# A change to a kernel

A Trainium2 kernel in raw Bass. Each change is traced through the code before it is run; then its result is given, and at the end why.

## The inputs

From the reference program:

~~~python
D_MODEL = 1024
BATCH = 1
SEQ = 512
DEPTH = 2
DEC_BATCH = 8
DEC_SEQ = 4
PAST_LEN = 256
PAGE_SIZE = 128
N_A = DEPTH // 2
N_B = DEPTH - N_A
RWKV_HEAD = 64
RWKV_H = D_MODEL // RWKV_HEAD
LORA_DECAY = 64
LORA_A = 64
LORA_V = 32
LORA_G = 160
GN_EPS = 64e-5
N_HEADS = 16
HEAD_DIM = 64
N_KV = 4
GROUP = N_HEADS // N_KV
CMP_STRIDE = 16
CMP_LEN = 2 * CMP_STRIDE
CMP_HID = 2 * HEAD_DIM
SEL_BLOCK = 64
N_SEL = 16
WINDOW = 512
Q_BLOCK = 64
QROW_BUDGET = 256
D_FF = 2816
RMS_EPS = 1e-6
NEG_INF = -1e30
FORCED_SCORE = 1e4
kernel_name = 'yoco_rwkv7_nsa_macaron_step'
RWKV_PARAMS = ('rw_mu', 'rw_w_rkv', 'rw_w0', 'rw_w1', 'rw_w2', 'rw_a0', 'rw_a1', 'rw_a2',
               'rw_g1', 'rw_g2', 'rw_k_k', 'rw_k_a', 'rw_r_k', 'rw_lnx_w', 'rw_lnx_b', 'rw_w_o')
~~~

The reference program's inputs, by name, type and shape:

~~~text
x_prompt: float32 [1, 512, 1024]
x_sample: float32 [8, 4, 1024]
cache_cs: float32 [20, 128, 4, 4, 64]
cache_win: float32 [8, 256, 2, 4, 64]
state_shift: float32 [1, 8, 1024]
state_wkv: float32 [1, 8, 16, 64, 64]
page_table: int32 [8, 2]
norm_g: float32 [2, 3, 1024]
ffn_w_in: float32 [2, 2, 1024, 5632]
ffn_w_out: float32 [2, 2, 2816, 1024]
rw_mu: float32 [1, 6, 1024]
rw_w_rkv: float32 [1, 3, 1024, 1024]
rw_w0: float32 [1, 1024]
rw_w1: float32 [1, 1024, 64]
rw_w2: float32 [1, 64, 1024]
rw_a0: float32 [1, 1024]
rw_a1: float32 [1, 1024, 64]
rw_a2: float32 [1, 64, 1024]
rw_g1: float32 [1, 1024, 160]
rw_g2: float32 [1, 160, 1024]
rw_k_k: float32 [1, 1024]
rw_k_a: float32 [1, 1024]
rw_r_k: float32 [1, 16, 64]
rw_lnx_w: float32 [1, 1024]
rw_lnx_b: float32 [1, 1024]
rw_w_o: float32 [1, 1024, 1024]
rw_v0: float32 [0, 1024]
rw_v1: float32 [0, 1024, 32]
rw_v2: float32 [0, 32, 1024]
kv_norm_g: float32 [1024]
kv_w: float32 [1024, 1536]
cmp_pos: float32 [2, 32, 64]
cmp_w1: float32 [2, 2048, 128]
cmp_w2: float32 [2, 128, 64]
b_w_in: float32 [1, 1024, 1072]
b_w_o: float32 [1, 1024, 1024]
final_g: float32 [1024]
~~~

## The kernel

This version passes the check below. Parts that the changes do not touch are left out, as marked.

~~~python
import math
from contextlib import ExitStack
import numpy as np
import concourse.bass as bass
from concourse import mybir
F32 = mybir.dt.float32
F32R = mybir.dt.float32r
I32 = mybir.dt.int32
ALU = mybir.AluOpType
ACT = mybir.ActivationFunctionType
AX = mybir.AxisListType.X
P = 128
D = 1024
DT = D // P
SEQ, DEC_B, DEC_T = 512, 8, 4
TOK = SEQ + DEC_B * DEC_T
# ... lines 17 to 19 left out
FTA = 12
FTB = FT - FTA
NH, HD, NKV = 16, 64, 4
PAST, PAGE = 256, 128
NPG = PAST // PAGE
CH = 64
NCMP = SEQ // 16
# ... lines 27 to 31 left out
SLOT = DT * TOK
# ... lines 33 to 37 left out
HH = 3 * SLOT
HL = HH + FTA * TOK
# ... lines 40 to 57 left out
VTOK = KEYS + 4 * TOK
ATAB = VTOK + 2560
KSLC_C, VSLC_C, VWIN_C = XH, XH + 4096, XR
QT = XR + SLOT
ATT = QT + SLOT
SBUF, PTB0 = ATT, ATT + 3168
# ... lines 64 to 82 left out
C_ID, C_ONE, C_BLK, C_HSEL, C_RESET = 0, 128, 256, 384, 512
# ... lines 84 to 93 left out
T_D0, T_DC, T_DH, T_DD = 0, 512, 640, 640 + 1280
T_PT2 = T_DD + 1024
LEVELS_P, LEVELS_D = (2, 4, 8, 16, 32), (2,)
def head_of(i, par):
    return (2 * (i // 4) + par) * 4 + i % 4
SLOPES = [float(np.exp2(np.float32(-8.0 * (h + 1) / NH))) for h in range(NH)]
def constants():
# ... lines 101 to 108 left out
    c[:, C_HSEL:C_HSEL + DT * NH] = hs.reshape(P, -1)
# ... lines 110 to 117 left out
    for n, m in enumerate(mp):
# ... lines 119 to 123 left out
    for n, m in enumerate(md):
# ... lines 125 to 127 left out
    expand = np.zeros((NH, DT, P), np.float32)
    for h in range(NH):
# ... lines 130 to 132 left out
    att = np.zeros((P, T_PT2), np.float32)
    att[:, T_D0:T_D0 + SEQ] = np.where(d0 <= 0, d0, NEG)
    dc = (16 * np.arange(NCMP)[None, None, :] + 31) - (P * np.arange(4)[None, :, None] + p[:, :, None])
    att[:, T_DC:T_DC + P] = np.where(dc <= 0, dc, NEG).reshape(P, P)
    j, h, tt = np.arange(P) // 64, (np.arange(P) % 64) // DEC_T, np.arange(P) % DEC_T
    slope = np.array(SLOPES, np.float32)[h][:, None]
# ... lines 139 to 150 left out
    att[:, T_DD:T_DD + 768] = dd.reshape(P, 768)
    att[:, T_DD + 768:T_DD + 1024] = (np.arange(PAST)[None, :] - pos) * slope
    valid = (np.arange(P) >= 31).astype(np.float32)[:, None]
    return c, expand.reshape(NH, D), att, valid
class Steps:
    def __init__(self, engine, sem):
        self.engine, self.sem, self.n = engine, sem, 0
# ... lines 158 to 161 left out
    def wait(self, n=None):
        self.engine.wait_ge(self.sem, self.n if n is None else n)
def program(nc, I, O):
    with ExitStack() as ctx:
# ... lines 166 to 170 left out
        arena = sb("arena", [P, ARENA])
# ... lines 172 to 177 left out
        hh, hl = split_at("hh", HH, FTA, TOK), split_at("hl", HL, FTA, TOK)
# ... lines 179 to 186 left out
        pst = ctx.enter_context(nc.psum_tensor("banks", [P, 8, 512], F32))
        def ar(off, *shape, p0=0, p1=P):
            n = 1
            for x in shape:
                n *= x
            v = arena[p0:p1, off:off + n]
            if len(shape) == 2:
                v = v.rearrange("p (a b) -> p a b", a=shape[0])
            elif len(shape) == 3:
                v = v.rearrange("p (a b c) -> p a b c", a=shape[0], b=shape[1])
            elif len(shape) == 4:
                v = v.rearrange("p (a b c d) -> p a b c d", a=shape[0], b=shape[1], c=shape[2])
            return v
        hT, xn = ar(H0, DT, TOK), ar(XN, DT, TOK)
        xr = ar(XR, DT, TOK)
        ident = const[:, C_ID:C_ID + P]
        ones = const[:, C_ONE:C_ONE + P]
        blk = const[:, C_BLK:C_BLK + P]
        hsel = const[:, C_HSEL:C_HSEL + DT * NH].rearrange("p (f h) -> p f h", f=DT)
# ... lines 206 to 218 left out
        w_w2, w_a2 = ar(LORA + 2304, D, p1=64), ar(LORA + 3328, D, p1=64)
        gs = ar(GS, 2, TOK)
        shift0 = ar(SHIFT0, DT, DEC_B)
        w_g2a, w_g2b = ar(G2, D), ar(G2 + 1024, D, p1=32)
        expand = ar(G2 + 1024, D, p0=32, p1=48)
        bc = ar(BC, TOK, p0=32, p1=48)
# ... lines 225 to 229 left out
        um = ar(CHB + 7 * 1024, 2, 2, 512, p1=32)
# ... lines 231 to 237 left out
        cpos = ar(CSM + 1280, 2, 32, p1=64)
        cw2 = ar(CSM + 1344, 2, HD)
        cred = ar(CSM + 1472, 2, P, p1=64)
        ctmp = ar(CSM + 1728, 32, P, p1=64)
        kcmp = ar(TAIL, 2, 160)
        vcmp_p, vcmp_d = ar(TAIL + 320, 256, p1=32), ar(TAIL + 576, 256)
        v_slc, v_win, v_new = ar(VTOK, 4, 256), ar(VTOK + 1024, 4, 256), ar(VTOK + 2048, 2, 256, p1=32)
# ... lines 245 to 251 stand in the diff
        gT = ar(ATT + 384, TOK, p1=48)
        gS = ar(ATT + 384 + TOK, 48, p1=32)
        qbd = sg[:].rearrange("p a b -> p (a b)")[:, 0:1024]\
            .rearrange("p (x b r) -> p x b r", x=2, b=DEC_B)
        landed = [sem("slot0_landed"), sem("slot1_landed")]
        multiplied = [sem("slot0_multiplied"), sem("slot1_multiplied")]
        taken = [sem("set0_taken"), sem("set1_taken")]
        w_hi = [sem("slot0_high"), sem("slot1_high")]
        w_split = [sem("slot0_split"), sem("slot1_split")]
        gate_done = [sem("gate0_done"), sem("gate1_done")]
# ... lines 262 to 289 left out
        table_in, caches_in, vwin_in, att_in = sem("table_in"), sem("caches_in"), sem("vwin_in"), sem("att_in")
        vt_mm, vt_ev = sem("vt_mm"), sem("vt_ev")
        gate_w_in, gate_mm, gate_sig, gate_tr, gates_done, gates_d_out, gates_d_in = (
            sem("gate_w_in"), sem("gate_mm"), sem("gate_sig"), sem("gate_tr"), sem("gates_done"),
            sem("gates_d_out"), sem("gates_d_in"))
        bias_ready, gates_s = sem("bias_ready"), sem("gates_s")
        score_mm, score_taken, negmax, exp_done, p_ready = (
            sem("score_mm"), sem("score_taken"), sem("negmax"), sem("exp_done"), sem("p_ready"))
        turned, turn_taken, o_mm, o_taken = sem("turned"), sem("turn_taken"), sem("o_mm"), sem("o_taken")
# ... lines 299 to 304 left out
        def _(sp):
            def stream(name, src):
                k0, n, _ = STAGES[name]
                with sp.Fori(0, n) as i:
                    for s in range(2):
                        sp.wait_ge(multiplied[s], i + k0)
                        sp.dma_start(raw[:, s, :], src[bass.ds(2 * i + s, 1)].rearrange("o p c -> p (o c)"))\
                            .then_inc(landed[s], 16)
            def stream_split(name, src, c0=0):
                k0, n, ks = STAGES[name]
                cols = cols_of(name)
                with sp.Fori(0, n) as i:
                    for s in range(2):
                        sp.wait_ge(w_split[s], i + ks)
                        sp.dma_start(raw[:, s, 0:cols],
                                     src[bass.ds(2 * i + s, 1)].rearrange("o p c -> p (o c)")[:, c0:c0 + cols])\
# ... lines 321 to 353 left out
        def _(pe):
# ... lines 355 to 367 left out
            def times(bank, s, tile, ah, al, start, stop):
                w = slice(tile * P, (tile + 1) * P)
                for wt, a, first, last in ((wh, ah, start, False), (wh, al, False, False), (wl, ah, False, stop)):
                    for half in range(2):
                        ins = mm(pst[:, bank + half, 0:HALF], wt[:, s, w], a[:, half * HALF:(half + 1) * HALF],
# ... lines 373 to 528 left out
            for u in range(5):
# ... lines 530 to 555 left out
                if u < 4:
                    for q in range(2):
                        t0 = u * P + 64 * q
                        turns = 2 * u + q
                        pe.wait_ge(st_ready, turns + 1)
# ... lines 561 to 568 left out
                        pe.wait_ge(pe_order, turns + 1)
# ... lines 570 to 608 left out
                else:
# ... lines 610 to 626 left out
                    for ft in range(DT):
                        last = pe.transpose(buf[0:32, ft * P:(ft + 1) * P], y0[:, ft, 0, :], ident)
# ... lines 629 to 631 left out
                    for h in range(NH):
# ... lines 633 to 638 left out
                    for h in range(NH):
# ... lines 640 to 716 left out
            for n, (src, tl) in enumerate([(8, t) for t in range(4)] + [(10, t) for t in range(4)]
# ... lines 718 to 722 left out
                for p in range(2):
                    last = pe.transpose(pst[0:m, b, p * P:(p + 1) * P], kvT[:, src + p, tl * P:tl * P + m],
                                        ident)
# ... lines 726 to 741 left out
            for tl in range(5):
                m = P if tl < 4 else 32
                last = pe.transpose(pst[0:m, 2, tl * 48:tl * 48 + 48], gT[:, tl * P:tl * P + m],
                                    ident[0:48, 0:48])
# ... lines 746 to 748 left out
            def scores(e):
                i, p, qt = e // 8, e // 4 % 2, e % 4
                f = slice(64 * p, 64 * p + 64)
                nk = P * (qt + 1)
                q = qT[f, i, qt * P:(qt + 1) * P]
                if e >= 2:
                    pe.wait_ge(score_taken, 3 * (e - 1))
                mm(pst[:, 2 * (e % 2), 0:nk], q, kslc[f, i // 4, 0:nk], start=True, stop=True)
                mm(pst[:, 2 * (e % 2) + 1, 0:nk], q, kwin[f, i // 4, 0:nk], start=True, stop=True)
# ... lines 758 to 784 stand in the diff
                    mm(out, v_slc[:, x, c], pt[:, x, :], start=(x == 0), stop=False)
                for x in range(qt + 1):
# ... lines 787 to 799 stand in the diff
            pe.wait_ge(o_taken, 16)
            for u in range(4):
                ee = E + u
                pe.wait_ge(score_taken, 3 * E + 2 * u)
                for j in range(2):
                    b = 2 * u + j
                    r = slice(64 * j, 64 * j + 64)
                    for out, src in ((pst[r, 0, 0:128], lambda x: kcmp[:, x, 32:160]),
# ... lines 808 to 810 left out
                                      lambda x: kslc_c[:, 2 * b:2 * b + 2, x, :]),
                                     (pst[r, 1, 256:512], lambda x: kwin_c[:, b, x, :])):
                        for x in range(2):
                            last = mm(out, qbd[:, x, b, :], src(x), start=(x == 0), stop=(x == 1))
                last.then_inc(score_mm, 1)
# ... lines 816 to 823 stand in the diff
                    b = 2 * u + j
                    for x in range(2):
                        c, rows = slice(x * P, (x + 1) * P), slice(64 * j + 32 * x, 64 * j + 32 * x + 32)
                        o = (b * 2 + x) * 32
                        out = pst[:, 5, o:o + 32]
                        mm(out, vcmp_d[:, c], pt[:, 0, rows], start=True, stop=False)
                        for pg in range(NPG):
                            mm(out, vslc_c[:, 2 * b + pg, c], pt[:, 1 + pg, rows], start=False, stop=False)
                            mm(out, vwin_c[:, 2 * b + pg, c], pt[:, 3 + pg, rows], start=False, stop=False)
                        mm(out, v_new[:, 0, c], pt[0:32, 5, rows], start=False, stop=False)
                        last = mm(out, v_new[:, 1, c], pt[0:32, 6, rows], start=False, stop=True)
                last.then_inc(o_mm, 1)
            pe.wait_ge(o_taken, 20)
# ... lines 837 to 841 left out
        def _(act):
            def split(name, i, s):
# ... lines 844 to 847 left out
                act.activation(wh[:, s, 0:cols], raw[:, s, 0:cols], ACT.Copy).then_inc(w_hi[s], 1)
# ... lines 849 to 871 left out
            def norm(n, splits):
                act.wait_ge(sum_done, n + 1)
                act.activation(halves(sg[:, 0, :]), bank2(0), ACT.Sqrt, bias=eps[:], scale=1.0 / D)\
                   .then_inc(root_done, 1)
                if splits is not None:
                    for ft in range(DT):
                        act.wait_ge(xr_done, splits * DT + ft + 1)
                        act.activation(xh[:, ft, :], xr[:, ft, :], ACT.Copy).then_inc(xh_done, 1)
            def ffn(f, n, following=None):
                def hidden(name, before):
                    k0 = STAGES[name][0]
                    def finish(i, s):
# ... lines 884 to 887 left out
                        act.activation(hh[:, bass.ds(2 * i + s, 1), :].rearrange("p o c -> p (o c)"),
                                       sg[:, s, :], ACT.Copy).then_inc(hid_hi[s], 1)
# ... lines 890 to 918 left out
            for n, (fn, out) in enumerate(((ACT.Tanh, sg[0:64, 0, :]), (ACT.Copy, sg[0:64, 1, :]),
# ... lines 920 to 926 left out
            for ft in range(DT):
                e = ft % 2
                act.wait_ge(lw_mm, ft + 1)
                act.activation(halves(sigw[:, ft, :]), bank2(4 * e), ACT.Sigmoid, bias=par(Q_W0, ft))\
                   .then_inc(lw_sig, 1)
                act.activation(halves(a_t[:, ft, :]), bank2(4 * e + 2), ACT.Sigmoid, bias=par(Q_A0, ft))\
                   .then_inc(lw_sig, 1)
            k0, pairs, _ = STAGES["v"]
            for n in range(2 * pairs):
                s = n % 2
                act.wait_ge(multiplied[s], k0 + n // 2 + 1)
                for m in range(2):
                    ins = act.activation(halves(t_v[:, 2 * n + m, :]), bank2(4 * s + 2 * m), ACT.Copy)
                ins.then_inc(taken[s], 1)
            k0 = STAGES["rk"][0]
            for m in range(DT):
# ... lines 943 to 951 left out
                act.activation(halves(KR), bank2(2), ACT.Copy)
                act.activation(halves(RR), bank2(0), ACT.Copy).then_inc(taken[s], 1)
# ... lines 954 to 956 left out
            act.activation(halves(bc), pst[32:48, 6:8, 0:HALF], ACT.Copy).then_inc(bonus_done, 1)
# ... lines 958 to 960 left out
            for u in range(5):
                n = P if u < 4 else 32
                levels = LEVELS_P if u < 4 else LEVELS_D
                for b, dst in ((0, V_), (1, B_), (2, K_)):
                    act.activation(dst[0:n], flat(empty(b)[0:n]), ACT.Copy).then_inc(emptied[b], 1)
                skip(3, 0, 1, 2, 3)
                for x in range(len(levels)):
                    if u < 4:
                        act.activation(PP, flat(empty(0)), ACT.Copy).then_inc(emptied[0], 1)
                    else:
                        src = flat(empty(0)[0:32]).rearrange("p (a c) -> p a c", a=NH)[:, :, 0:32]
                        act.activation(PP[0:32].rearrange("p (a c) -> p a c", a=NH)[:, :, 0:32], src, ACT.Copy)\
                           .then_inc(emptied[0], 1)
                    skip(*((1, 2) if x < len(levels) - 1 else (2,)))
                if u < 4:
                    for q in range(2):
                        r = slice(64 * q, 64 * q + 64)
                        act.activation(PP[r], flat(empty(3)[r]), ACT.Copy).then_inc(emptied[3], 1)
                        act.activation(UU[r], flat(empty(0)[r]), ACT.Copy).then_inc(emptied[0], 1)
                        t0 = u * P + 64 * q
                        buf = empty(1)
                        for p in range(2):
                            f = slice(64 * p, 64 * p + 64)
                            ins = act.activation(t_r[f, :, t0:t0 + 64],
                                                 buf[f, p, :].rearrange("p (f t) -> p f t", f=DT), ACT.Copy)
                        ins.then_inc(emptied[1], 1)
                        skip(2)
                else:
                    act.activation(PP[0:32], flat(empty(3)[0:32]), ACT.Copy).then_inc(emptied[3], 1)
                    buf = empty(1)
                    for p in range(2):
                        f = slice(64 * p, 64 * p + 64)
                        ins = act.activation(y0[f].rearrange("p f x t -> p (f x t)"), buf[f, p, :], ACT.Copy)
                    ins.then_inc(emptied[1], 1)
                    skip(0)
                    act.activation(UU[0:32], flat(empty(2)[0:32]), ACT.Copy).then_inc(emptied[2], 1)
# ... lines 997 to 1013 left out
            for n in range(2 * pairs):
                s = n % 2
                act.wait_ge(multiplied[s], k0 + n // 2 + 1)
                for m in range(2):
                    ins = act.activation(halves(kvT[:, 2 * n + m, :]), bank2(4 * s + 2 * m), ACT.Copy)
# ... lines 1019 to 1021 left out
            act.activation(cmpT[:, :, :, 0:SEQ].rearrange("p a b c -> p (a b) c"), kvT[:, 4:8, 0:SEQ], ACT.Copy)\
               .then_inc(kv_done, 1)
            act.wait_ge(cmp_mm, 1)
            act.activation(cbias[:, 0:2], pst[:, 4, 0:2], ACT.Copy).then_inc(cmp_ev, 1)
            act.wait_ge(cmp_ev, 1)
            act.wait_ge(chid_zero, 1)
            for kv in range(2):
                act.wait_ge(cmp_mm, 2 + kv)
                for p in range(2):
                    act.activation(chid[:, 2 * kv + p, :, 0:NBLK],
                                   pst[:, 2 * kv + p, 0:2 * NBLK].rearrange("p (x n) -> p x n", x=2),
                                   ACT.Gelu_apprx_tanh, bias=cbias[:, kv:kv + 1]).then_inc(cmp_ev, 1)
            act.wait_ge(cmp_mm, 4)
            act.activation(kcmp, pst[:, 5, 0:320].rearrange("p (x n) -> p x n", x=2), ACT.Copy).then_inc(cmp_ev, 1)
            act.activation(vcmp_p, pst[0:32, 6, 0:256], ACT.Copy).then_inc(cmp_ev, 1)
            act.activation(vcmp_d, pst[:, 7, 0:256], ACT.Copy).then_inc(cmp_ev, 1)
            act.wait_ge(cmp_mm, 4)
            for n in range(10):
                act.wait_ge(vt_mm, n + 1)
                b = n % 4
                if n < 8:
                    dst, m = (v_slc, v_win)[n // 4][:, n % 4, :], P
                else:
                    dst, m = v_new[:, n - 8, :], 32
                act.activation(dst, pst[0:m, b, 0:256], ACT.Copy).then_inc(vt_ev, 1)
# ... lines 1047 to 1055 left out
            for n in range(2 * pairs):
# ... lines 1057 to 1059 left out
                act.wait_ge(multiplied[s], k0 + n // 2 + 1)
                for m in range(2):
                    ins = act.activation(halves(qT[:, 2 * n + m, :]), bank2(4 * s + 2 * m), ACT.Copy,
                                         scale=HD ** -0.5)
                ins.then_inc(taken[s], 1)
            act.wait_ge(gate_mm, 1)
# ... lines 1066 to 1079 stand in the diff
                    ins = act.activation(s[:, c], s[:, c], ACT.Exp, bias=sm[:, x, 4 + n:5 + n],
                                         accum_out=sm[:, x, 8 + n:9 + n])
                ins.then_inc(exp_done, 1)
            def copies(e):
# ... lines 1084 to 1097 stand in the diff
                act.wait_ge(negmax, e + 1)
                for n, c in enumerate((slice(0, 128), slice(128, 416), slice(416, 704))):
                    ins = act.activation(s[:, c], s[:, c], ACT.Exp, bias=sm[:, x, 4 + n:5 + n],
                                         accum_out=sm[:, x, 8 + n:9 + n])
# ... lines 1102 to 1113 stand in the diff
            act.wait_ge(o_taken, 20)
            for ft in range(DT):
                act.activation(xh[:, ft, :], oT[:, ft, :], ACT.Copy).then_inc(oh_done, 1)
            pipeline("bo", squares("bo", 6, 2), "inA3")
            norm(6, 4)
            ffn(3, 7)
            norm(7, None)
        @block.vector
        def _(dve):
# ... lines 1123 to 1150 left out
            def norm(n, q, splits=None, last=False):
# ... lines 1152 to 1158 left out
                dst = xn if splits is None else xr
                for ft in range(DT):
                    ins = dve.scalar_tensor_tensor(out=dst[:, ft, :], in0=hT[:, ft, :], scalar=par(q, ft),
                                                   in1=sg[:, 1, :], op0=ALU.mult, op1=ALU.mult)
# ... lines 1163 to 1172 left out
            def ffn(f, n, following=None):
                def hidden(name, before):
                    def finish(i, s):
                        dve.wait_ge(gate_done[s], i + (before + 1))
                        dve.tensor_tensor(halves(sg[:, s, :]), halves(sg[:, s, :]), bank2(4 * s + 2), ALU.mult)\
# ... lines 1178 to 1180 left out
                        dve.tensor_tensor(hl[:, t, :].rearrange("p o c -> p (o c)"), sg[:, s, :],
                                          hh[:, t, :].rearrange("p o c -> p (o c)").bitcast(F32), ALU.subtract)\
# ... lines 1183 to 1189 left out
            def add(name, tiles, factor, n=None):
                k0 = STAGES[name][0]
                def finish(i, s):
                    dve.wait_ge(multiplied[s], i + (k0 + 1))
                    for m in range(tiles):
                        dst = hT[:, bass.ds((2 * i + s) * tiles + m, 1), :]\
                            .rearrange("p o (h c) -> p (o h) c", h=2)
                        ins = dve.scalar_tensor_tensor(out=dst, in0=bank2(4 * s + 2 * m), scalar=factor,
                                                       in1=dst, op0=ALU.mult, op1=ALU.add)
# ... lines 1199 to 1214 left out
            do(dve.tensor_scalar(const[:, C_PAR + 21 * 8:C_PAR + 22 * 8],
                                 const[:, C_PAR + Q_KA * 8:C_PAR + Q_KA * 8 + 8], -1.0, 1.0, ALU.mult, ALU.add))
# ... lines 1217 to 1227 left out
            do(dve.tensor_scalar(xx[:, :, 0:1], xn[:, :, 0:1], -1.0, None, ALU.mult))
# ... lines 1229 to 1233 left out
            for c, dst in ((3, xs_w), (4, xs_a), (5, xs_g), (0, xs_r), (1, xs_k), (2, xs_v)):
                for ft in range(DT):
                    ins = dve.scalar_tensor_tensor(out=dst[:, ft, :], in0=xx[:, ft, :], scalar=par(Q_MU + c, ft),
                                                   in1=xn[:, ft, :], op0=ALU.mult, op1=ALU.add)
                ins.then_inc(xs_done, 1)
            for ft in range(DT):
# ... lines 1240 to 1242 left out
                dve.tensor_tensor_scan(cumw[:, ft, :], reset, sigw[:, ft, :], 0.0, ALU.mult, ALU.add)\
                   .then_inc(cum_done, 1)
            dve.wait_ge(lora_act, 4)
            for m in range(DT):
# ... lines 1247 to 1258 left out
                dve.tensor_tensor(SQ, KK_, KK_, ALU.mult).then_inc(kksq_done, 1)
# ... lines 1260 to 1276 left out
                dve.scalar_tensor_tensor(out=SQ, in0=RR, scalar=par(Q_RK, m), in1=KP,
                                         op0=ALU.mult, op1=ALU.mult).then_inc(rk_done, 1)
                own.wait()
                do(dve.tensor_tensor(t_b[:, m, :], KR, EN, ALU.mult))
                dve.tensor_tensor(t_k[:, m, :], KP, EN, ALU.mult).then_inc(temps_free, 1)
# ... lines 1282 to 1289 left out
            for u in range(5):
# ... lines 1291 to 1294 left out
                eye = const[0:n, C_I:C_I + c].unsqueeze(1).to_broadcast([n, NH, c])
                skip(0, 1, 2)
                def masked(dst, b, x, n=n, c=c):
                    return dve.tensor_tensor(by_head(dst[0:n], c), by_head(flat(empty(b)[0:n]), c), mask(x), ALU.mult)
# ... lines 1299 to 1301 left out
                do(dve.tensor_tensor(by_head(XT[0:n], c), by_head(ABT[0:n], c), mask(M_UP), ALU.mult))
# ... lines 1303 to 1322 left out
                if u < 4:
                    for q in range(2):
# ... lines 1325 to 1330 left out
                        dve.tensor_tensor(st[:], st[:], w, ALU.mult).then_inc(st_ready, 1)
                        st_ready_n[0] += 1
                else:
# ... lines 1334 to 1344 left out
                    for p in range(2):
                        f = slice(64 * p, 64 * p + 64)
                        src = buf[f, p, :].rearrange("p (f t) -> p f t", f=DT)[:, :, 0:32]
                        ins = dve.tensor_tensor(t_r[f, :, SEQ:TOK], src, y0[f, :, 1, :], ALU.add)
                    ins.then_inc(emptied[1], 1)
                    for ft in range(DT):
# ... lines 1351 to 1355 left out
                        dve.tensor_tensor(s0T[:, ft], s0T[:, ft], w, ALU.mult).then_inc(wkv_ready, 1)
            first_seen = list(seen)
            for ft in range(DT):
                buf = empty(ft % 4)[:, :, 0:HALF]
                dve.scalar_tensor_tensor(out=halves(t_r[:, ft, :]), in0=buf, scalar=-1.0 / HD,
                                         in1=halves(t_r[:, ft, :]), op0=ALU.mult, op1=ALU.add)\
                   .then_inc(emptied[ft % 4], 1)
            for ft in range(DT):
                buf = empty(ft % 4)[:, :, 0:HALF]
                dve.tensor_scalar(halves(t_k[:, ft, :]), buf, 1.0 / HD, GN_EPS, ALU.mult, ALU.add)\
                   .then_inc(emptied[ft % 4], 1)
            for ft in range(DT):
# ... lines 1368 to 1371 left out
                do(dve.tensor_tensor(t_r[:, ft, :], t_r[:, ft, :], t_k[:, ft, :], ALU.mult))
                own.wait()
                do(dve.tensor_scalar(t_r[:, ft, :], t_r[:, ft, :], par(Q_LNW, ft), par(Q_LNB, ft),
                                     ALU.mult, ALU.add))
            for ft in range(DT):
                buf = empty(ft % 4)[:, :, 0:HALF]
                do(dve.tensor_tensor(halves(t_a[:, ft, :]), halves(t_v[:, ft, :]), buf, ALU.mult))
# ... lines 1379 to 1381 left out
            for ft in range(DT):
                buf = empty(ft % 4)[:, :, 0:HALF]
                dve.wait_ge(emptied[ft % 4], first_seen[ft % 4] + 5 + ft // 4)
                dve.tensor_tensor(halves(t_r[:, ft, :]), halves(t_r[:, ft, :]), buf, ALU.mult)\
# ... lines 1386 to 1413 left out
            dve.tensor_copy(gS, pst[0:32, 2, 192:240]).then_inc(gates_s, 1)
# ... lines 1415 to 1417 left out
            dve.wait_ge(att_in, 16)
            dve.tensor_scalar(g0, g0, cbias[:, 2:3], None, ALU.mult).then_inc(gates_done, 1)
# ... lines 1420 to 1423 left out
            for x in range(2):
                for p in range(2):
                    f = slice(64 * p, 64 * p + 64)
                    src = qT[f, 4 * x:4 * x + 4, SEQ:TOK].rearrange("p g (b t) -> p g b t", t=DEC_T)
                    dst = qbd[f, x].rearrange("p b (x k g t) -> p x k g b t", x=2, k=2, g=4)[:, x, p]
                    for g in range(4):
                        ins = dve.tensor_copy(dst[:, g], src[:, g])
# ... lines 1431 to 1453 stand in the diff
                do(dve.reciprocal(sm[:, x, 12:15], sm[:, x, 8:11]))
                own.wait()
                do(dve.tensor_tensor(sm[:, x, 8:11], sm[:, x, 12:15],
                                     g_p[:, qt, 3 * h:3 * h + 3], ALU.mult))
                own.wait()
                for n, c in ((1, slice(0, nk)), (2, slice(512, 512 + nk)), (0, slice(1024, 1024 + NCMP))):
                    ins = dve.tensor_scalar(s[:, c], s[:, c], sm[:, x, 8 + n:9 + n], None, ALU.mult)
                ins.then_inc(p_ready, 1)
            def take_out(hh):
                i, p = hh // 2, hh % 2
# ... lines 1464 to 1476 stand in the diff
                e = E + u
                s, x = sbuf[u % 2], u % 2
                dve.wait_ge(score_mm, e + 1)
                if u == 0:
                    dve.wait_ge(turned, 3 * E)
                if u >= 2:
                    dve.wait_ge(turned, 3 * E + 2 * (u - 1))
                dve.wait_ge(p_ready, e)
                dd = att[:, T_DD + 192 * u:T_DD + 192 * u + 192]
                dc = att[:, T_DD + 768:T_DD + 1024]
                do(dve.tensor_tensor(s[:, 0:128], pst[:, 0, 0:128], dd[:, 0:128], ALU.add))
                do(dve.tensor_tensor(s[:, 384:416], pst[:, 0, 128:160], dd[:, 128:160], ALU.add))
                dve.tensor_tensor(s[:, 672:704], pst[:, 0, 160:192], dd[:, 160:192], ALU.add)\
                   .then_inc(score_taken, 1)
                do(dve.tensor_tensor(s[:, 128:384], pst[:, 1, 0:256], dc, ALU.add))
                dve.tensor_tensor(s[:, 416:672], pst[:, 1, 256:512], dc, ALU.add).then_inc(score_taken, 1)
                own.wait()
                dve.wait_ge(score_taken, 3 * E + 2 * u + 2)
                for n, c in enumerate((slice(0, 128), slice(128, 416), slice(416, 704))):
                    do(dve.tensor_reduce(sm[:, x, n:n + 1], s[:, c], AX, ALU.max))
                own.wait()
                dve.tensor_scalar(sm[:, x, 4:7], sm[:, x, 0:3], -1.0, None, ALU.mult).then_inc(negmax, 1)
# ... lines 1499 to 1501 left out
                do(dve.tensor_tensor(sm[:, x, 8:11], sm[:, x, 12:15], g_d[:, u, :], ALU.mult))
                own.wait()
                for n, c in enumerate((slice(0, 128), slice(128, 416), slice(416, 704))):
                    ins = dve.tensor_scalar(s[:, c], s[:, c], sm[:, x, 8 + n:9 + n], None, ALU.mult)
                ins.then_inc(p_ready, 1)
            dve.wait_ge(o_mm, E + 4)
            for x in range(2):
                for p in range(2):
                    f = slice(64 * p, 64 * p + 64)
                    src = pst[f, 5, :].rearrange("p (b x k g t) -> p x k g b t", b=DEC_B, x=2, k=2, g=4)[:, x, p]
                    dst = oT[f, 4 * x:4 * x + 4, SEQ:TOK].rearrange("p g (b t) -> p g b t", t=DEC_T)
                    for g in range(4):
                        ins = dve.tensor_copy(dst[:, g], src[:, g])
                    ins.then_inc(o_taken, 1)
# ... lines 1516 to 1526 left out
        def _(pool):
# ... lines 1528 to 1530 left out
            for dst, src in ((w_w1, "w1"), (w_a1, "a1"), (w_g1, "g1"), (w_w2, "w2"), (w_a2, "a2"),
                             (shift0, "shift0")):
                pool.dma_start(dst, I[src]).then_inc(lora_in, 16)
# ... lines 1534 to 1537 left out
            pool.dma_start(cbias[:, 2:3], I["valid"]).then_inc(att_in, 16)
# ... lines 1539 to 1543 left out
            for u in range(5):
# ... lines 1545 to 1548 left out
                for x in range(len(levels)):
# ... lines 1550 to 1553 left out
                    m = const[0:n, o:o + c].unsqueeze(1).to_broadcast([n, NH, c])
                    al = AL[0:n].rearrange("p (a c) -> p a c", a=NH)[:, :, 0:c]
                    ab = ABT[0:n].rearrange("p (a c) -> p a c", a=NH)[:, :, 0:c]
                    pool.tensor_tensor(al, ab, m, ALU.mult).then_inc(al_ready, 1)
# ... lines 1558 to 1560 left out
            for ft in range(DT):
# ... lines 1562 to 1564 left out
                for p in range(2):
                    h, o = 2 * ft + p, p * 512 + ft * 64
                    seq = const[0:32, C_SEQ:C_SEQ + DEC_B].unsqueeze(2).to_broadcast([32, DEC_B, HD])
                    for n, src in enumerate((UU[0:32, o:o + 64], V_[0:32, h * 64:h * 64 + 64])):
                        dst = um[:, p, n, :].rearrange("p (b i) -> p b i", b=DEC_B)
                        own.do(pool.tensor_tensor(dst, src.unsqueeze(1).to_broadcast([32, DEC_B, HD]), seq, ALU.mult))
# ... lines 1571 to 1586 left out
            with pool.Fori(0, DEC_B * NPG) as i:
                page = pool.value_load(ptab[0:1, bass.ds(i, 1)], min_val=0, max_val=I["pages"].shape[0] - 1)
                src = I["pages"][bass.ds(page, 1), :, 0:512].rearrange("o p (a t) -> p (o a) t", a=4)
                dst = cmpT.rearrange("p a b c -> p (a b) c")[:, :, bass.ds(SEQ + i * PAGE, PAGE)]
                pool.dma_start(dst, src).then_inc(cache_cmp_in, 16)
            pool.memset(chid[:, :, :, NBLK:NBLK + 1], 0.0).then_inc(chid_zero, 1)
            pool.wait_ge(cw_in, 64)
            for kv in range(2):
                if kv:
                    pool.wait_ge(cred_done, kv)
                pool.tensor_tensor(ctmp, cw1[0:64, kv], cpos[:, kv, :].unsqueeze(2).to_broadcast([64, 32, P]),
                                   ALU.mult).then_inc(cprod, 1)
# ... lines 1599 to 1608 left out
                pool.dma_start(O["s_winv"][b, PAST - DEC_T:PAST, :], v_new[DEC_T * b:DEC_T * b + DEC_T, 1, :])\
                    .then_inc(win_out, 16)
            pool.dma_start(att, I["att"]).then_inc(att_in, 16)
            k = end_of("outB2")
            pool.wait_ge(multiplied[0], k)
            pool.wait_ge(multiplied[1], k)
# ... lines 1615 to 1620 stand in the diff
                page = pool.value_load(ptab[0:1, bass.ds(i, 1)], min_val=0, max_val=I["pages"].shape[0] - 1)
                pool.dma_start(kslc_c[:, bass.ds(i, 1)].rearrange("p o x t -> p (o x t)"),
                               I["pages"][bass.ds(page, 1), :, 512:768].rearrange("o p c -> p (o c)"))\
                    .then_inc(caches_in, 16)
                pool.dma_start(vslc_c[:, bass.ds(i, 1), :].rearrange("p o c -> p (o c)"),
                               I["pages"][bass.ds(page, 1), :, 768:1024].rearrange("o p c -> p (o c)"))\
                    .then_inc(caches_in, 16)
            pool.dma_start(vwin_c, I["win_v"].rearrange("b (g p) c -> p (b g) c", g=NPG)).then_inc(vwin_in, 16)
            pool.wait_ge(gates_s, 1)
            pool.dma_start(I["scratch"], gS).then_inc(gates_d_out, 16)
            pool.wait_ge(gates_d_out, 16)
            for b in range(DEC_B):
# ... lines 1633 to 1645 stand in the diff
    x = w.reshape(*lead, k // P, P, n // P // group, group, P)
    d = len(lead)
    x = x.transpose(*range(d), d + 2, d + 1, d + 3, d + 0, d + 4)
    return np.ascontiguousarray(x).reshape(*lead, n // P // group, P, group * k)
def by_feature(v):
# ... lines 1651 to 1653 left out
def kernel(**inputs):
# ... lines 1655 to 1658 left out
    head_order = [head_of(i, p) for i in range(DT) for p in range(2)]
    cols = np.concatenate([np.arange(h * HD, h * HD + HD) for h in head_order])
    const, expand, att, valid = constants()
# ... lines 1662 to 1676 left out
    arrays = {
# ... lines 1678 to 1690 left out
        "expand": expand, "att": att, "valid": valid,
# ... lines 1692 to 1697 left out
    in_map, I, O = {}, {}, {}
    for name, v in arrays.items():
        v = np.ascontiguousarray(v)
        in_map[f"in_{name}"] = v
        I[name] = nc.dram_tensor(f"in_{name}", v.shape, mybir.dt.from_np(v.dtype), kind="ExternalInput").ap()
    I["scratch"] = nc.dram_tensor("scratch", (DEC_B * DEC_T, 48), F32, kind="Internal").ap()
# ... lines 1704 to 1710 left out
    p_wkv = r["p_wkv"].reshape(2, HD, DT, HD).transpose(2, 0, 3, 1).reshape(1, 1, NH, HD, HD)
    s_wkv = r["s_wkv"].reshape(2, HD, DT, DEC_B, HD).transpose(3, 2, 0, 4, 1).reshape(1, DEC_B, NH, HD, HD)
# ... lines 1713 to 1720 left out
~~~

## The check

Each version is built for the chip and then run in the instruction-level simulator with its race detector on. The run must end, and the outputs must be finite and agree with the reference within bounds. A version can fail by a data race, a semaphore race, a deadlock, NaN or inf, wrong values, a read of memory that it has not written, or a refusal by the build. The simulator fills memory that was never written with NaN and refuses most reads of bytes that still belong to an earlier tile.

## Change 1, to the kernel above

~~~diff
--- before.py
+++ after.py
@@ -245,7 +245,7 @@
         kwin_c, kslc_c = ar(KWIN_C, DEC_B, 2, PAST), ar(KSLC_C, DEC_B * NPG, 2, PAGE)
         vslc_c, vwin_c = ar(VSLC_C, DEC_B * NPG, 256), ar(VWIN_C, DEC_B * NPG, 256)
         qT = oT = ar(QT, DT, TOK)
-        sbuf = [ar(SBUF, 1056), ar(SBUF + 1056, 1056)]
+        sbuf = [ar(SBUF + n * 1056, 1056) for n in range(3)]
         ptb = [ar(PTB0, 9, P), ar(PTB1, 9, P)]
         att = ar(ATAB, T_PT2)
         wgt = ar(ATT, DT, 48)
@@ -758,27 +758,28 @@
                 if e >= 1:
                     pe.wait_ge(score_taken, 3 * e - 2)
                 mm(pst[:, 4, 0:NCMP], q, kcmp[f, i // 4, 0:NCMP], start=True, stop=True).then_inc(score_mm, 1)
-            def turn_group(blocks, n):
-                if n >= 2:
-                    pe.wait_ge(turn_taken, n - 1)
+            def turn_group(blocks, bank, c0, free):
+                if free > 0:
+                    pe.wait_ge(turn_taken, free)
                 for x, (src, m) in enumerate(blocks):
-                    last = pe.transpose(pst[0:m, 6 + n % 2, x * P:(x + 1) * P], src, ident)
+                    last = pe.transpose(pst[0:m, bank, c0 + x * P:c0 + (x + 1) * P], src, ident)
                 last.then_inc(turned, 1)
             def turn_probs(e):
                 qt = e % 4
-                s = sbuf[e % 2]
+                s = sbuf[e % 3]
                 pe.wait_ge(p_ready, e + 1)
-                turn_group([(s[:, x * P:(x + 1) * P], P) for x in range(qt + 1)], 3 * e)
-                turn_group([(s[:, 512 + x * P:512 + (x + 1) * P], P) for x in range(qt + 1)], 3 * e + 1)
-                turn_group([(s[:, 1024:1024 + NCMP], NCMP)], 3 * e + 2)
+                turn_group([(s[:, x * P:(x + 1) * P], P) for x in range(qt + 1)], 6, 0, 3 * e)
+                turn_group([(s[:, 512 + x * P:512 + (x + 1) * P], P) for x in range(qt + 1)], 7, 0, 3 * e - 1)
+            def turn_cmp(e):
+                turn_group([(sbuf[e % 3][:, 1024:1024 + NCMP], NCMP)], 6, 0, 3 * e + 1)
             def values(e):
                 i, p, qt = e // 8, e // 4 % 2, e % 4
                 f = slice(64 * p, 64 * p + 64)
                 kvh = 2 * (i // 4) + p
                 pt = ptb[e % 2]
                 pe.wait_ge(turn_taken, 3 * e + 3)
-                if qt == 0 and e >= 4:
-                    pe.wait_ge(o_taken, e // 4)
+                if qt == 0 and e >= 8:
+                    pe.wait_ge(o_taken, e // 4 - 1)
                 out = pst[f, 5, qt * P:(qt + 1) * P]
                 c = slice(kvh * 64, kvh * 64 + 64)
                 for x in range(qt + 1):
@@ -787,13 +788,15 @@
                     mm(out, v_win[:, x, c], pt[:, 4 + x, :], start=False, stop=False)
                 mm(out, vcmp_p[:, c], pt[0:NCMP, 8, :], start=False, stop=True).then_inc(o_mm, 1)
             E = 2 * DT * 4
-            for e in range(E + 2):
+            for e in range(E + 3):
+                if 2 <= e <= E + 1:
+                    turn_probs(e - 2)
                 if e < E:
                     scores(e)
-                if 1 <= e <= E:
-                    turn_probs(e - 1)
-                if e >= 2:
-                    values(e - 2)
+                if 2 <= e <= E + 1:
+                    turn_cmp(e - 2)
+                if e >= 3:
+                    values(e - 3)
             pe.wait_ge(qbd_done, 4)
             pe.wait_ge(caches_in, 16 * (2 * DEC_B * NPG + 1))
             pe.wait_ge(vwin_in, 16)
@@ -816,8 +819,8 @@
                 pe.wait_ge(p_ready, ee + 1)
                 s = sbuf[u % 2]
                 turn_group([(s[:, x * P:(x + 1) * P], P) for x in range(3)]
-                           + [(s[:, 416:544], P)], 3 * E + 2 * u)
-                turn_group([(s[:, 544:672], P), (s[:, 384:416], 32), (s[:, 672:704], 32)], 3 * E + 2 * u + 1)
+                           + [(s[:, 416:544], P)], 6, 0, 3 * E + 2 * u - 1)
+                turn_group([(s[:, 544:672], P), (s[:, 384:416], 32), (s[:, 672:704], 32)], 7, 0, 3 * E + 2 * u)
                 pe.wait_ge(turn_taken, 3 * E + 2 * u + 2)
                 pt = ptb[u % 2]
                 for j in range(2):
@@ -1066,14 +1069,13 @@
             act.activation(halves(gT), pst[0:48, 0:2, 0:HALF], ACT.Sigmoid).then_inc(gate_sig, 1)
             E = 2 * DT * 4
             turns = [0]
-            def copy_turned(dst, m, n):
+            def copy_turned(dst, m, n, b, c0=0):
                 act.wait_ge(turned, turns[0] + 1)
-                b = 6 + turns[0] % 2
                 turns[0] += 1
-                act.activation(dst, pst[0:m, b, 0:n * P].rearrange("p (x c) -> p x c", x=n), ACT.Copy)\
+                act.activation(dst, pst[0:m, b, c0:c0 + n * P].rearrange("p (x c) -> p x c", x=n), ACT.Copy)\
                    .then_inc(turn_taken, 1)
             def exps(e):
-                qt, s, x = e % 4, sbuf[e % 2], e % 2
+                qt, s, x = e % 4, sbuf[e % 3], e % 2
                 nk = P * (qt + 1)
                 act.wait_ge(negmax, e + 1)
                 for n, c in enumerate((slice(1024, 1024 + NCMP), slice(0, nk), slice(512, 512 + nk))):
@@ -1084,14 +1086,14 @@
                 qt, pt = e % 4, ptb[e % 2]
                 if e >= 2:
                     act.wait_ge(o_mm, e - 1)
-                copy_turned(pt[:, 0:qt + 1, :], P, qt + 1)
-                copy_turned(pt[:, 4:4 + qt + 1, :], P, qt + 1)
-                copy_turned(pt[0:NCMP, 8:9, :], NCMP, 1)
-            for e in range(E + 1):
-                if e < E:
-                    exps(e)
-                if e >= 1:
-                    copies(e - 1)
+                copy_turned(pt[:, 0:qt + 1, :], P, qt + 1, 6)
+                copy_turned(pt[:, 4:4 + qt + 1, :], P, qt + 1, 7)
+                copy_turned(pt[0:NCMP, 8:9, :], NCMP, 1, 6)
+            for e in range(1, E + 2):
+                if e <= E:
+                    exps(e - 1)
+                if e >= 2:
+                    copies(e - 2)
             for u in range(4):
                 e = E + u
                 s, x = sbuf[u % 2], u % 2
@@ -1102,12 +1104,11 @@
                 ins.then_inc(exp_done, 1)
                 pt = ptb[u % 2]
                 act.wait_ge(o_mm, E if u < 2 else E + u - 1)
-                copy_turned(pt[:, 0:4, :], P, 4)
+                copy_turned(pt[:, 0:4, :], P, 4, 6)
                 act.wait_ge(turned, turns[0] + 1)
-                b = 6 + turns[0] % 2
                 turns[0] += 1
-                act.activation(pt[:, 4, :], pst[:, b, 0:P], ACT.Copy)
-                act.activation(pt[0:32, 5:7, :], pst[0:32, b, P:3 * P].rearrange("p (x c) -> p x c", x=2),
+                act.activation(pt[:, 4, :], pst[:, 7, 0:P], ACT.Copy)
+                act.activation(pt[0:32, 5:7, :], pst[0:32, 7, P:3 * P].rearrange("p (x c) -> p x c", x=2),
                                ACT.Copy).then_inc(turn_taken, 1)
             act.wait_ge(o_mm, E + 4)
             split("bo", 0, 0)
@@ -1431,23 +1432,23 @@
                     ins.then_inc(qbd_done, 1)
             E = 2 * DT * 4
             def bias_max(e):
-                hh, qt, s, x = e // 4, e % 4, sbuf[e % 2], e % 2
+                hh, qt, s, x = e // 4, e % 4, sbuf[e % 3], e % 2
                 nk = P * (qt + 1)
                 if qt == 0:
                     dve.wait_ge(bias_ready, hh + 1)
                 dh = ar(ATAB + T_DH + 640 * (hh % 2), 640)
                 dve.wait_ge(score_mm, e + 1)
-                if e >= 2:
-                    dve.wait_ge(turned, 3 * (e - 1))
-                for n, (c, bank, w, t) in enumerate((
-                        (1024, 4, NCMP, 512 + qt * NCMP), (0, 2 * (e % 2), nk, (3 - qt) * P),
-                        (512, 2 * (e % 2) + 1, nk, (3 - qt) * P))):
-                    dve.tensor_tensor_reduce(s[:, c:c + w], pst[:, bank, 0:w], dh[:, t:t + w], 1.0, -3e38,
+                if e >= 3:
+                    dve.wait_ge(turned, 3 * (e - 2))
+                for n, (c, bank, c0, w, t) in enumerate((
+                        (1024, 4, 0, NCMP, 512 + qt * NCMP), (0, 2 * (e % 2), 0, nk, (3 - qt) * P),
+                        (512, 2 * (e % 2) + 1, 0, nk, (3 - qt) * P))):
+                    dve.tensor_tensor_reduce(s[:, c:c + w], pst[:, bank, c0:c0 + w], dh[:, t:t + w], 1.0, -3e38,
                                              ALU.add, ALU.max, sm[:, x, n:n + 1]).then_inc(score_taken, 1)
                 dve.wait_ge(score_taken, 3 * e + 3)
                 dve.tensor_scalar(sm[:, x, 4:7], sm[:, x, 0:3], -1.0, None, ALU.mult).then_inc(negmax, 1)
             def scale(e):
-                hh, qt, s, x = e // 4, e % 4, sbuf[e % 2], e % 2
+                hh, qt, s, x = e // 4, e % 4, sbuf[e % 3], e % 2
                 nk = P * (qt + 1)
                 h = head_of(hh // 2, hh % 2)
                 dve.wait_ge(exp_done, e + 1)
@@ -1464,13 +1465,13 @@
                 f = slice(64 * p, 64 * p + 64)
                 dve.wait_ge(o_mm, 4 * hh + 4)
                 dve.tensor_copy(oT[f, i, 0:SEQ], pst[f, 5, :]).then_inc(o_taken, 1)
-            for e in range(E + 3):
+            for e in range(E + 1):
                 if e < E:
                     bias_max(e)
-                if 1 <= e <= E:
+                if e >= 1:
                     scale(e - 1)
-                if e >= 5 and (e - 5) % 4 == 0 and (e - 5) // 4 < NH - 1:
-                    take_out((e - 5) // 4)
+                if e >= 7 and (e - 7) % 4 == 0:
+                    take_out((e - 7) // 4)
             take_out(NH - 1)
             dve.wait_ge(gates_d_in, 16 * DEC_B)
             for u in range(4):
@@ -1615,6 +1616,15 @@
             pool.dma_start(wgt, I["w_gate"]).then_inc(gate_w_in, 16)
             pool.wait_ge(xn_split, DT * 4)
             pool.memset(sg[:].rearrange("p a b -> p (a b)")[:, 0:1024], 0.0).then_inc(qbd_zero, 1)
+            pool.wait_ge(att_in, 32)
+            def bias(hh):
+                if hh >= 2:
+                    pool.wait_ge(score_taken, 12 * (hh - 1))
+                dst = ar(ATAB + T_DH + 640 * (hh % 2), 640)
+                pool.tensor_scalar(dst, att[:, 0:640], SLOPES[head_of(hh // 2, hh % 2)], None, ALU.mult)\
+                    .then_inc(bias_ready, 1)
+            bias(0)
+            bias(1)
             pool.wait_ge(gate_mm, 1)
             pool.dma_start(kwin_c, I["win_k"].rearrange("b p x t -> p b x t")).then_inc(caches_in, 16)
             with pool.Fori(0, DEC_B * NPG) as i:
@@ -1633,13 +1643,8 @@
                 pool.dma_start(g_d[64 * (b % 2):64 * (b % 2) + 64, b // 2, :],
                                I["scratch"].rearrange("(b t) (h c) -> b h t c", c=3, t=DEC_T)[b])\
                     .then_inc(gates_d_in, 16)
-            pool.wait_ge(att_in, 32)
-            for hh in range(NH):
-                if hh >= 2:
-                    pool.wait_ge(score_taken, 12 * (hh - 1))
-                dst = ar(ATAB + T_DH + 640 * (hh % 2), 640)
-                pool.tensor_scalar(dst, att[:, 0:640], SLOPES[head_of(hh // 2, hh % 2)], None, ALU.mult)\
-                    .then_inc(bias_ready, 1)
+            for hh in range(2, NH):
+                bias(hh)
 def tiles_of(w, group):
     k, n = w.shape[-2:]
     lead = w.shape[:-2]
~~~

### Trace

1. The diff, hunk by hunk.
 - `sbuf` grows from two to three buffers of 1056 columns at ATT.
 - PE: `turn_group` takes an explicit bank and threshold; `turn_cmp` is split off; `values` waits for `o_taken, e // 4 - 1` from e = 8; the loop becomes turn_probs(e-2), scores(e), turn_cmp(e-2), values(e-3).
 - PE decode: banks 6 and 7, thresholds 3E+2u-1 and 3E+2u.
 - ACT: `copy_turned` takes a bank; exps(e-1) then copies(e-2); the decode copies use fixed banks.
 - DVE: `sbuf[e % 3]`, `turned` threshold 3(e-2); take_out moves to e = 7, 11, and so on.
 - Pool: `wait_ge(att_in, 32)`, `bias(0)` and `bias(1)` move ahead of the `gate_mm` wait; the other heads stay at the end.

2. Space for the third buffer. `SBUF, PTB0 = ATT, ATT + 3168`, and 3 * 1056 = 3168. sbuf[2] covers ATT+2112 to ATT+3168 and stops exactly at PTB0. No printed name that the attention uses lies in that range, and the allocation does not grow.

3. Do the turn banks hold? For e, the groups are number 3e+1 (bank 6), 3e+2 (bank 7) and 3e+3 (bank 6). The first waits for 3e, which is the cmp copy of e-1. The second waits for 3e-1, the window copy of e-1; at e = 0 that is -1 and is skipped. The third waits for 3e+1, this e's own first copy. For e = 5: 15, 14, 16. ACT copies in the order 6, 7, 6, which matches. No transpose enters a bank still being copied.

4. Decode at u = 0, E = 64: bank 6 was last used by group 192, but the threshold is 191. Is it one short? PE has already run values(63), which waits for `turn_taken, 3 * e + 3` = 192, so the bank is empty. At u = 1 the thresholds are 193 and 194, exactly the two copies of u = 0.

5. Is there a cycle? Take PE trip 10: turn_probs(8) needs p_ready 9, from scale(8) in DVE trip 9. scores(10) needs score_taken 30 (bias_max(9) complete) and 28, both earlier than bias_max(10). turn_cmp(8) needs turn_taken 25, from copies(8) on ACT after exps(9); exps(9) needs negmax 10, from DVE trip 9. copies(8) needs o_mm 7, from values(6) in PE trip 9. values(7) needs turn_taken 24, already met in turn_probs(8). The first trips only fill the pipeline. PE ends at e = 66 with values(63), ACT at 65 with copies(63), and DVE at 64 with scale(63). Every wait points backward, so no hang.

6. Buffer reuse. bias_max(e) writes sbuf[e%3], last held by e-3, and waits for turned 3(e-2), which is all three groups through e-3. The statistics `sm` are still two deep: can exps(e) overwrite `sm[:, x, 8:11]` under scale(e-2)? bias_max(e) waits for score_mm e+1, and scores(e) follows turn_probs(e-2), which waited for p_ready e-1, the completion of scale(e-2). The new PE order closes this. ptb[e%2] is guarded by o_mm e-1.

7. Score banks: 2*(e%2) and its neighbour wait for score_taken 3(e-1), completion of e-2. Bank 4 waits for 3e-2, the first reduce of e-1, which is the cmp one. Both hold.

8. Bank 5. Head hh uses the 64-partition half p, reused by hh+2. values(8) waits for o_taken 1, take_out(0). Meanwhile take_out(0) may read partitions 0-63 while PE writes 64-127. The Trainium skill's PSUM page says different quadrants of one bank may be accessed together. take_outs run at e = 7 to 63 for heads 0 to 14, and head 15 follows. take_out(hh) writes oT over qT of its own head, whose scores finished before o_mm 4hh+4.

9. Decode buffers: u = 0 waits for turned 192, so all three buffers are free; u = 1 follows on DVE. Its p_ready and o_mm counts still match.

10. The Pool move: operands first. `att_in` reaches 32 through the `valid` and `att` DMAs, both issued earlier. bias writes ATAB+640 to ATAB+1920, below T_DD = 1920, after att has landed. bias(2) waits for score_taken 12, the last reader of table 0. The tables themselves are sound.

11. What else did the old position order? Before, the first `bias_ready` came after these Pool lines: `pool.wait_ge(gates_s, 1)`, `pool.dma_start(I["scratch"], gS).then_inc(gates_d_out, 16)`, `pool.wait_ge(gates_d_out, 16)`. bias_max(0) waits for `bias_ready, hh + 1`, so no score could be written before the DMA had finished reading gS. Now bias_ready reaches 2 before Pool even waits for gate_mm.

12. Does gS share bytes with a score buffer? `gS = ar(ATT + 384 + TOK, 48, p1=32)`, TOK = 512 + 32 = 544, so gS is ATT+928 to ATT+976 on partitions 0-31. sbuf[0] is ATT to ATT+1056. At e = 0, nk = 128: columns 0-128, 512-640 and 1024-1056, no overlap. At e = 3, 3 % 3 = 0 and qt = 3, nk = 512: the window reduce writes columns 512-1024, which covers 928-976. exps(3) and scale(3) write there too.

13. Does another line order e = 3 after the DMA? bias_max(3) needs bias_ready 1 (taken at e = 0), score_mm 4 and turned 3. scores(3) and turn_probs(0) depend on score_taken, p_ready and turn_taken, all from DVE, ACT and PE. None of these carries gates_d_out. The DVE wait for `gates_d_in, 16 * DEC_B` comes only after the prompt loop. `gates_s` orders the writing of gS, not its reading. Heads from 2 on are ordered by bias_ready 3, but e = 3 is in head 0. A few DVE lines before the loop and PE lines 746-748 are left out; the printed lines show no such wait.

14. How likely is contact in time? Before the gS DMA, Pool issues the kwin load, sixteen trips of a value_load and two DMAs, and the vwin load. The DMA page gives SWDGE about 1 µs to first byte, and Pool must generate all those descriptors. DVE reaches e = 3 after three short rounds. So the overwrite may well precede the read, sending scores to `scratch` as decode gates. With or without that, read and write are unordered.

15. Weighing: bank, buffer and semaphore counts of the new pipeline close. The fault is the lost ordering between Pool's DMA read of gS and DVE's write of sbuf[0] at e = 3. Wrong decode gates could follow, but the race detector should meet the unordered access first. The remaining doubt is a wait in unprinted lines. The forecast is a data race.

Verdict before the run: it fails with a data race (chance of passing: 12 in 100).

### Result

The version failed with a data race.

~~~text
RaceCondition: Single-core race (core 0)
READ(arena) without proper synchronization with prior op WRITE(arena) which is DVE instruction #892, but this READ is only synchronized with DVE instructions through #820. The current op is SDMA packets on SWDGE queue 0 (qPoolDynamic) engines 0,1,2,3,4,5,6,7,8,9,10,11,12,13,14,15 (#86 on engine 0).
Prior Instruction I-16201 : DVE TensorScalarPtr out=[dt.float32@arena_set+22272:[[43520, 128], [1, 512]]] in=[dt.float32@arena_set+22272:[[43520, 128], [1, 512]], dt.float32@sm_set+26:[[32, 128], [1, 1]]] op0=AluOpType.mult reverse0=False op1=AluOpType.bypass reverse1=False apply_transpose=False is_tensor_scalar_addr=False is_scalar_tensor_tensor=False is_tensor_tensor_scan=False negate_second_output=False 
Current Instruction I-17849 :  PL DMACopy wait:S[gates_s]>=1 out=[dt.float32@scratch_set:[[48, 32], [1, 48]]] in=[dt.float32@arena_set+22688:[[43520, 32], [1, 48]]] queue=qPoolDynamic mode=Copy oob_is_err=True cce_op=AluOpType.bypass single_packet=False ant_dge_precooked=False  update:S[gates_d_out]+=16
~~~

## Trying a fix

Steps 11 to 13 found it: the DMA reading `gS` at 22688 is unordered with DVE #892, the 512-column window multiply of scale(3) at 22272. DVE needs `gates_d_out` before e = 3, the first score block reaching `gS`; waiting there keeps the early tables.

~~~diff
--- before.py
+++ after.py
@@ -1441,4 +1441,6 @@
                 if e >= 3:
                     dve.wait_ge(turned, 3 * (e - 2))
+                if e == 3:
+                    dve.wait_ge(gates_d_out, 16)
                 for n, (c, bank, c0, w, t) in enumerate((
                         (1024, 4, 0, NCMP, 512 + qt * NCMP), (0, 2 * (e % 2), 0, nk, (3 - qt) * P),
~~~

The full count of 16 means the DMA has finished reading `gS`; bias_max(3) then follows it, and exps(3) and scale(3) follow through negmax 4 and exp_done 4. Pool reaches that DMA needing only `gate_mm` and `gates_s` among printed waits, so no cycle forms. The remaining risk is a later fault that the early stop hid, in bank 5 or the third buffer; the printed counts close there. Chance of passing: 85 in 100.

The patched version passed the check.

The run confirms that DVE's wait on `gates_d_out` cures the race under the check; the patched version was not run on a chip. Trips 0 to 2 can still overlap the DMA, and later trips give that overlap up. The wait could also stand just before the window reduce. "needing only `gate_mm` and `gates_s`" is false: printed waits on `xn_split`, `multiplied`, `att_in` and others also precede the DMA. The patched run ended, so no cycle closed, left-out lines included.

## Why change 1 failed

A compute engine's write that is to follow a DMA's read of the same bytes must be ordered after that DMA's completion, for example by a wait on its own engine or one passed on by another engine's later signal; the rule comes from code and message. Besides `bias_ready`, `sbuf[e % 2]` protected `gS`: `sbuf[0]` got only even e, with nk at most 384, so columns below 896 or from 1024. The change removed both protections for e = 3. On a chip nothing ordered the two either, so the DMA could store probabilities as decode gates. The Trainium skill's DMA page accepts only the full count as completion.

The trace in hindsight. Steps 11 to 13 decided it. Step 5 is false in "scores(10) needs score_taken 30 (bias_max(9) complete)": `3 * (e - 1)` is 27, completion of `bias_max(8)`; 28 is right, and no cycle follows. Step 11 names the lost Pool order correctly but misses the second protection, the old rotation `e % 2`. The failing result settles step 13's doubt about unprinted waits, and step 14's timing in the simulator: the write came first. Step 14's estimate was a guess, and the timing on a chip was not measured. The patched version passed, so no later fault showed in the check.

To carry over. When a buffer rotation changes or a producer is moved ahead of a DMA wait, list every alias inside the buffers, recompute which trips reach its columns, and find what orders those writes after the alias's last read.
